# A change to a kernel

A Trainium2 kernel in Tile. Each change is traced through the code before it is run; then its result is given, and at the end why.

## The inputs

From the reference program:

~~~python
D_MODEL = 1024
BATCH = 1
SEQ = 1024
DEPTH = 2
CHUNK = 64
Q_BLOCK = 128
NORM_EPS = 1e-6
SB_HEADS = 8
SB_HEAD_DIM = 64
SB_WIDTH = SB_HEADS * SB_HEAD_DIM
POOL_WINDOWS = (2, 4, 8, 16)
POOL_GROUPS = len(POOL_WINDOWS)
POOL_WIDTH = D_MODEL - SB_WIDTH
POOL_GROUP_DIM = POOL_WIDTH // POOL_GROUPS
EVEN_IN_WIDTH = 3 * SB_WIDTH + POOL_WIDTH
EVEN_MIX_WIDTH = SB_WIDTH + POOL_WIDTH
GLA_HEADS = 4
GLA_KEY_WIDTH = D_MODEL // 2
GLA_VALUE_WIDTH = D_MODEL
GLA_KEY_DIM = GLA_KEY_WIDTH // GLA_HEADS
GLA_VALUE_DIM = GLA_VALUE_WIDTH // GLA_HEADS
GLA_GATE_RANK = 16
GLA_TAU = 16.0
ODD_IN_WIDTH = 2 * GLA_KEY_WIDTH + 2 * GLA_VALUE_WIDTH + GLA_GATE_RANK
FFN_HIDDEN = 2816
CONV_WIDTH = 3
N_EVEN = (DEPTH + 1) // 2
N_ODD = DEPTH // 2
kernel_name = "hybrid_stickbreak_pool_gla_convffn"
_drawn_inputs = setup_inputs
def setup_inputs(seed: int = 0) -> dict:
    key = jax.random.key(seed)
    ks = jax.random.split(key, 20)
    f32 = jnp.float32
    def nrm(k, shape, scale):
        return jax.random.normal(k, shape, f32) * scale
    return {
        "x": nrm(ks[0], (BATCH, SEQ, D_MODEL), 1.0),
        "mix_norm_even": 1.0 + nrm(ks[1], (N_EVEN, D_MODEL), 0.02),
        "w_in_even": nrm(ks[2], (N_EVEN, D_MODEL, EVEN_IN_WIDTH), D_MODEL ** -0.5),
        "sb_q_gain": 1.0 + nrm(ks[3], (N_EVEN, SB_HEAD_DIM), 0.02),
        "sb_k_gain": 1.0 + nrm(ks[4], (N_EVEN, SB_HEAD_DIM), 0.02),
        "pool_w": nrm(ks[5], (N_EVEN, POOL_GROUPS, POOL_GROUP_DIM, POOL_GROUP_DIM), POOL_GROUP_DIM ** -0.5),
        "pool_scale": 1.0 + nrm(ks[6], (N_EVEN, POOL_WIDTH), 0.1),
        "w_out_even": nrm(ks[7], (N_EVEN, EVEN_MIX_WIDTH, D_MODEL), EVEN_MIX_WIDTH ** -0.5),
        "mix_norm_odd": 1.0 + nrm(ks[8], (N_ODD, D_MODEL), 0.02),
        "w_in_odd": nrm(ks[9], (N_ODD, D_MODEL, ODD_IN_WIDTH), D_MODEL ** -0.5),
        "gla_w_a2": nrm(ks[10], (N_ODD, GLA_GATE_RANK, GLA_KEY_WIDTH), GLA_GATE_RANK ** -0.5),
        "gla_b_a": nrm(ks[11], (N_ODD, GLA_KEY_WIDTH), 0.01),
        "gla_o_gain": 1.0 + nrm(ks[12], (N_ODD, GLA_VALUE_DIM), 0.02),
        "w_out_odd": nrm(ks[13], (N_ODD, GLA_VALUE_WIDTH, D_MODEL), GLA_VALUE_WIDTH ** -0.5),
        "ffn_norm": 1.0 + nrm(ks[14], (DEPTH, D_MODEL), 0.02),
        "ffn_w_up": nrm(ks[15], (DEPTH, D_MODEL, 2 * FFN_HIDDEN), D_MODEL ** -0.5),
        "ffn_conv_w": nrm(ks[16], (DEPTH, CONV_WIDTH, 2 * FFN_HIDDEN), CONV_WIDTH ** -0.5),
        "ffn_conv_b": nrm(ks[17], (DEPTH, 2 * FFN_HIDDEN), 0.01),
        "ffn_w_down": nrm(ks[18], (DEPTH, FFN_HIDDEN, D_MODEL), FFN_HIDDEN ** -0.5),
    }
def setup_inputs(seed=0):
    import zlib
    import numpy as np
    out = dict(_drawn_inputs(seed))
    spreads = {}
    factors = {'mix_norm_even': 2.816,
     'sb_q_gain': 8.0,
     'sb_k_gain': 8.0,
     'mix_norm_odd': 3.473,
     'gla_b_a': 22.145,
     'gla_o_gain': 21.871,
     'ffn_norm': 2.878,
     'ffn_conv_b': 6.012}
    for name, (base, spread) in spreads.items():
        noise = np.random.default_rng([zlib.crc32(name.encode()), seed]).standard_normal(out[name].shape)
        drawn = base * np.exp(spread * noise) if base else spread * noise
        out[name] = __import__('jax').numpy.asarray(drawn.astype(out[name].dtype))
    for name, factor in factors.items():
        out[name] = (out[name] * factor).astype(out[name].dtype)
    return out
~~~

## The kernel

This version passes the check below. Parts that the changes do not touch are left out, as marked.

~~~python
import itertools
from contextlib import ExitStack
from types import SimpleNamespace
import numpy as np
import concourse.bass as bass
import concourse.tile as tile
from concourse import mybir
from concourse.masks import make_identity
from concourse._compat import with_exitstack
F32 = mybir.dt.float32
R32 = mybir.dt.float32r
AF = mybir.ActivationFunctionType
ALU = mybir.AluOpType
P = 128
T = 1024
D = 1024
KT = D // P
NT = T // P
EPS = 1e-6
MASK = 1e30
HEADS = 8
HD = 64
NPAIR = HEADS // 2
POOLG = 4
HALO = 16
GH = 4
GDK = 128
GDV = 256
RANK = 16
NCH = T // 64
TAU = 16.0
FH = 2816
FT = FH // P
FGROUP = 2
C_MIXE = 0
C_FFN0 = 8
C_MIXO = 16
C_FFN1 = 24
C_QG = 32
C_KG = 33
C_PS = 34
C_BA = 38
C_OG = 42
C_CONV = 44
NPAR = C_CONV + 2 * 4 * 2 * FT
# ... lines 46 to 68 left out
):
    nc = tc.nc
    V, S, G, PE = nc.vector, nc.scalar, nc.gpsimd, nc.tensor
    PSUM = bass.MemoryType.PSUM
    ctx.enter_context(tc.manual_schedule(engines={mybir.EngineType.PE}))
    const = ctx.enter_context(tc.tile_pool(name="const", bufs=1))
    wpool = ctx.enter_context(tc.tile_pool(name="wpool", bufs=2))
    hpool = ctx.enter_context(tc.tile_pool(name="hpool", bufs=16))
    small = ctx.enter_context(tc.tile_pool(name="small", bufs=2))
    xpool = ctx.enter_context(tc.tile_pool(name="xpool", bufs=11))
    psum = ctx.enter_context(tc.tile_pool(name="psum", bufs=1, space=PSUM))
    dram = ctx.enter_context(tc.tile_pool(name="dram", bufs=1, space=bass.MemoryType.DRAM))
    def slot(dtype, name):
        return xpool.tile([P, T], dtype, tag="x", name=name)
    turns = {}
    def share_out(**uses):
        turns.clear()
        turns.update({u: itertools.cycle(b) for u, b in uses.items()})
    def bank(tag):
        return psum.tile([P, 512], F32, tag=f"bank{next(turns[tag])}", name=tag)
    share_out(lin=(0, 1), z=(2, 3), t=(4, 5), d=(6, 7))
    HALVES = [slice(0, 512), slice(512, 1024)]
    ORDER = [0, 4, 1, 5, 2, 6, 3, 7]
    def load_split(src, pool=None, tags=("whi", "wlo", "wraw"), eng=None, nb=2, raw=None, parts=None,
                   fetched=None):
        srcs = src if isinstance(src, list) else [src]
        n = sum(a.free_size() for a in srcs)
        pool = pool or wpool
        if fetched is not None:
            raw = fetched
        elif raw is None:
            raw = (pool if len(tags) > 2 else wpool).tile([P, n], F32, tag=tags[2] if len(tags) > 2 else "wraw",
                                                      name="wraw", bufs=2 if "draw" in tags else 1)
        hi = pool.tile([P, n], R32, tag=tags[0], name="whi", bufs=nb)
        lo = pool.tile([P, n], R32, tag=tags[1], name="wlo", bufs=nb)
        def fetch(cs):
            if not isinstance(src, list):
                nc.sync.dma_start(raw[:, cs], src[:, cs])
                return
            c = 0
            for a in src:
                to = raw[:, c:c + a.free_size()]
                nc.sync.dma_start(to if len(a.shape) == 2 else to.rearrange("p (m k) -> p m k", k=a.shape[2]), a)
                c += a.free_size()
        def part(cs):
            if fetched is None:
                fetch(cs)
            S.copy(hi[:, cs], raw[:, cs])
            (eng or V).tensor_tensor(lo[:, cs], raw[:, cs], hi[:, cs].bitcast(F32), op=ALU.subtract)
        if parts is not None:
            parts.extend(lambda cs=cs: part(cs) for cs in HALVES)
        else:
            part(slice(0, n))
        return hi, lo
    def mm3(out, w, a, first, last):
        (wh, wl), (ah, al) = w, a
        n = len(out)
        for i in range(n):
            PE.matmul(out[i], wh, ah[i], start=first, stop=False)
        for i in range(n):
            PE.matmul(out[i], wh, al[i], start=False, stop=False)
        for i in range(n):
            PE.matmul(out[i], wl, ah[i], start=False, stop=last)
    def halves(t):
        return [t[:, cs] for cs in HALVES]
    def run(*gens):
        for g in gens:
            for _ in g:
                pass
    class Filler:
        def __init__(self):
            self.gens, self.debt = [], 0.0
        def add(self, *gens):
            self.gens += gens
# ... lines 143 to 176 left out
    def primed(gen, load):
        c = next(gen)
        load()
        yield c
        yield from gen
    def linear(src, h, evac, tag, ks=None, eng=None, late=None):
        w = load_split(src, eng=eng) if not isinstance(src, tuple) else src
        ks = ks or list(range(KT))
        ps = [bank(tag), bank(tag)]
        for n, k in enumerate(ks):
            sl = slice(k * P, (k + 1) * P)
            mm3(ps, (w[0][:, sl], w[1][:, sl]), (halves(h[k][0]), halves(h[k][1])),
                n == 0, n == len(ks) - 1)
            yield 1.3
        if late is not None:
            late.append(lambda: [evac(cs, p) for cs, p in zip(HALVES, ps)])
            return
        for cs, p in zip(HALVES, ps):
            evac(cs, p)
    def linear_h(src, h, evac, ks=None, eng=None, tag="lin"):
        w = load_split(src, eng=eng) if not isinstance(src, tuple) else src
        ks = ks or list(range(KT))
        for cs in HALVES:
            ps = bank(tag)
            for n, k in enumerate(ks):
                sl = slice(n * P, (n + 1) * P)
                mm3([ps], (w[0][:, sl], w[1][:, sl]), ([h[k][0][:, cs]], [h[k][1][:, cs]]),
                    n == 0, n == len(ks) - 1)
                yield 0.65
            evac(cs, ps)
    class Norm:
        def __init__(self, gain_col, acc_tile, sq_tile, add_eng=None):
            self.col, self.acc_tile, self.sq_tile = gain_col, acc_tile, sq_tile
            self.h, self.add_eng = [], add_eng
        def add(self, x, parts=None):
            k = len(self.h)
            hi = hpool.tile([P, T], R32, tag="h", name="h_hi")
            lo = hpool.tile([P, T], R32, tag="h", name="h_lo")
            g = pcol(self.col + k)
            for cs in parts or [slice(0, T)]:
                S.activation(hi[:, cs], x[:, cs], AF.Copy, scale=g)
                V.scalar_tensor_tensor(lo[:, cs], x[:, cs], g, hi[:, cs].bitcast(F32), op0=ALU.mult,
                                       op1=ALU.subtract)
            self.h.append((hi, lo))
            if k == 0:
                self.acc = self.acc_tile()
                S.activation(self.acc, x, AF.Square)
                return
            sq = self.sq_tile()
            S.activation(sq, x, AF.Square)
            (self.add_eng or (V if k == KT - 1 else G)).tensor_tensor(self.acc, self.acc, sq, op=ALU.add)
        def stats(self, tag):
            st = bank(tag)
            for j in range(NT):
                PE.matmul(st[:, 2 * j:2 * j + 2], self.acc[:, j * P:(j + 1) * P], ones[:, 0:2],
                          start=True, stop=True, skip_group_check=True)
            rt = small.tile([P, NT], F32, tag="rt", name="rt")
            S.activation(rt, st[:, 0:2 * NT].rearrange("p (j c) -> p j c", c=2)[:, :, 0],
                         AF.Sqrt, scale=1.0 / D, bias=epsc)
            V.reciprocal(rstd_tok, rt)
            self.dg = self.sq_tile()
            V.tensor_tensor(self.dg.rearrange("p (j m) -> p j m", m=P),
                            ident.unsqueeze(1).to_broadcast([P, NT, P]),
                            rstd_tok.unsqueeze(2).to_broadcast([P, NT, P]), op=ALU.mult)
        def spread(self, tags):
            for cs in HALVES:
                bc = bank(next(tags))
                PE.matmul(bc, ones, self.dg[:, cs], start=True, stop=True)
                S.copy(rstd_bc[:, cs], bc)
    class NormBlocks(Norm):
        def __init__(self, layer, gain_col, acc_tile, sq_tile):
            Norm.__init__(self, gain_col, acc_tile, sq_tile)
            self.layer, self.n = layer, 0
            self.b11, self.b12, self.b21, self.b22 = [], [], [], []
        def block(self, src, g=None):
            t = hpool.tile([P, T], R32, tag="h", name="blk")
            hi, lo = t[:, 0:512], t[:, 512:T]
            S.activation(hi, src, AF.Copy, scale=g)
            V.scalar_tensor_tensor(lo, src, g, hi.bitcast(F32), op0=ALU.mult, op1=ALU.subtract)
            return t
        def add(self, m, x):
            xs[m] = dram.tile([P, T], F32, tag=f"xs{self.layer}_{m}", name="xs")
            nc.sync.dma_start(xs[m], x)
            g = pcol(self.col + m)
            if m < KT // 2:
                self.b11.append(self.block(x[:, 0:512], g))
                self.b12.append(self.block(x[:, 512:T], g))
            else:
                self.b21.append(self.block(x[:, 0:512], g))
                self.b22.append(self.block(x[:, 512:T], g))
            self.n += 1
            sq = self.acc_tile() if self.n == 1 else self.sq_tile()
            S.activation(sq, x, AF.Square)
            if self.n == 1:
                self.part = sq
            elif self.n < KT - 1:
                G.dma_start(self.part, sq, accum_op=ALU.add)
            elif self.n == KT - 1:
                self.acc = sq
            else:
                V.tensor_tensor(self.acc, self.acc, sq, op=ALU.add)
                V.tensor_tensor(self.acc, self.acc, self.part, op=ALU.add)
            if m < KT // 2:
                S.activation(x, x, AF.Copy, scale=g)
    prm = const.tile([P, NPAR], F32, name="prm")
    nc.sync.dma_start(prm[:, 0:C_CONV], par[:, 0:C_CONV])
    cntc = const.tile([P, 4, 16], F32, name="cntc")
    ident = const.tile([P, P], F32, name="ident")
    make_identity(nc, ident)
    ones = const.tile([P, P], F32, name="ones")
    G.memset(ones, 1.0)
    epsc = const.tile([P, 1], F32, name="epsc")
    G.memset(epsc, EPS)
    ind2 = const.tile([P, 2], F32, name="ind2")
# ... lines 291 to 293 left out
    rstd_bc = const.tile([P, T], F32, name="rstd_bc")
    rstd_tok = const.tile([P, NT], F32, name="rstd_tok")
    nbig = const.tile([P, P], R32, name="nbig")
    later = const.tile([P, P], R32, name="later")
    def pcol(c):
        return prm[:, c:c + 1]
    ev = ExitStack()
    ep = ev.enter_context(tc.tile_pool(name="even", bufs=2, reuse_waits="tile"))
    def etile(tag, dtype=F32, n=T, bufs=2):
        return ep.tile([P, n], dtype, tag=tag, name=tag, bufs=bufs)
# ... lines 304 to 307 left out
    S.activation(nbig, ident, AF.Copy, scale=-MASK)
    norm = Norm(C_MIXE, lambda: slot(F32, "nacc"), lambda: etile("kl"), V)
# ... lines 310 to 353 left out
    loaded = {}
    def load(name, src, **kw):
        loaded[name] = load_split(src, **kw)
    def qk_prep(p, start=None, then=None):
        if start is not None:
            qg = slot(F32, "qg")
        else:
            pair = qd, kd = [[dram.tile([P, T], F32, tag=f"{n}{p}_{i}", name=n) for i in range(2)] for n in "qk"]
        sc = small.tile([P, 2, NT, 2], F32, tag="sc", name="sc")
        sqs = {}
        def square(i, cs, ps):
            sqs[i, cs.start] = sq = etile("sq", F32, 512, 2)
            S.activation(sq, ps, AF.Square)
        def stats(i):
            st = bank("t" if start is None else "d")
            for j in range(NT):
                sq = sqs[i, 512 * (j // 4)]
                PE.matmul(st[:, 2 * j:2 * j + 2], sq[:, (j % 4) * P:(j % 4 + 1) * P], ind2,
                          start=True, stop=True, skip_group_check=True)
            rb = rstd_tok.unsqueeze(2).to_broadcast([P, NT, 2])
            V.tensor_tensor(sc[:, i], st[:, 0:16].rearrange("p (j c) -> p j c", c=2), rb, op=ALU.mult)
            V.tensor_tensor(sc[:, i], sc[:, i], rb, op=ALU.mult)
        def q_evac(cs, ps):
            g = pcol(C_QG)
            if start is not None:
                S.activation(qg[:, cs], ps, AF.Copy, scale=g)
                square(0, cs, ps)
                return
            t = etile("hq", R32, T, 1)
            S.activation(t[:, 0:512], ps, AF.Copy, scale=g)
            V.scalar_tensor_tensor(t[:, 512:T], ps, g, t[:, 0:512].bitcast(F32), op0=ALU.mult, op1=ALU.subtract)
            square(0, cs, ps)
            for i in range(2):
                nc.sync.dma_start(qd[i][:, cs], t[:, HALVES[i]].bitcast(F32))
        kg = etile("kg", F32, T, 1)
        def k_evac(cs, ps):
            S.activation(kg[:, cs], ps, AF.Copy, scale=pcol(C_KG))
            square(1, cs, ps)
# ... lines 392 to 412 left out
        S.activation(sf, sf, AF.Sqrt, scale=1.0 / HD, bias=epsc)
        V.reciprocal(sf, sf)
        V.tensor_tensor(sc, sc, rstd_tok.unsqueeze(1).unsqueeze(3).to_broadcast([P, 2, NT, 2]), op=ALU.mult)
        qsc = small.tile([P, 2, NT * 2], F32, tag="qsc", name="qsc", bufs=3)
# ... lines 417 to 428 left out
        for i, cs in enumerate(HALVES):
# ... lines 430 to 457 left out
        for cs in parts:
# ... lines 459 to 496 left out
    def pool_out(g, late=False):
        ob = o_b[g]
        gh, gl = load_split(poolw[g], ep, ("gh", "gl"), nb=1, fetched=praw[g])
        if late:
            ph, pl = (hpool.tile([P, T], R32, tag="h", name=n) for n in ("ph", "pl"))
        else:
            ph, pl = (wpool.tile([P, T], R32, tag=t, name=n) for t, n in (("whi", "ph"), ("wlo", "pl")))
# ... lines 504 to 507 left out
        for cs in HALVES:
# ... lines 509 to 512 left out
        if not late:
            o_d[g] = dram.tile([P, T], F32, tag=f"ob{g}", name="ob")
# ... lines 515 to 517 left out
    first, last = [5, 6, 0, 1, 2, 7], [4, 3]
    def out_w(m):
        return [woe[m][:, P:6 * P], wol[0][:, m * P:(m + 1) * P]]
    def split_h(k):
        if k - NPAIR in o_d:
            return load_split(o_d[k - NPAIR], hpool, ("h", "h"), nb=16, eng=G)
        src = o_a[k] if k < NPAIR else o_b[k - NPAIR]
        mh = hpool.tile([P, T], R32, tag="h", name="mh")
        ml = hpool.tile([P, T], R32, tag="h", name="ml")
        S.copy(mh, src)
        V.tensor_sub(ml, src, mh.bitcast(F32))
        return mh, ml
# ... lines 530 to 563 left out
    def out_tile(m, w, both=False):
        x[m] = slot(F32, "x")
        nc.sync.dma_start(x[m], xT[m * P:(m + 1) * P, :])
        for css in [HALVES] if both else [[cs] for cs in HALVES]:
            pss = [bank("lin") for _ in css]
            for n, k in enumerate((0, 7, 6, 1, 2, 5)):
                sl = slice(first.index(k) * P, (first.index(k) + 1) * P)
                mm3(pss, (w[0][:, sl], w[1][:, sl]), [[t[:, cs] for cs in css] for t in mix[k]], n == 0, n == 5)
                yield 0.65 * len(css)
            for cs, ps in zip(css, pss):
                V.tensor_tensor(x[m][:, cs], x[m][:, cs], ps, op=ALU.add)
# ... lines 575 to 608 left out
        S.activation(z, z, AF.Sigmoid, scale=qsc[:, 0, col:col + 1])
    def weights(u):
        n, pt, z, first_ = u.n, u.pt, u.z, u.above is None
        if not first_:
            V.tensor_copy(pt[:, n:n + 1], u.above.pt[:, 0:1])
        pr = pt[:, 0:n][:, ::-1]
        V.tensor_tensor_scan(pr, pr, z[:, ::-1], 1.0 if first_ else u.above.pt[:, 0:1],
                             op0=ALU.mult, op1=ALU.bypass)
        u.bt = etile("bt", F32, 512, 2)
        V.tensor_tensor(u.bt[:, 0:n], z, pt[:, 1:n + 1], op=ALU.mult)
    def transpose(u):
# ... lines 620 to 623 left out
        at = u.grp["at"]
        if u.c not in at:
            at[u.c] = (ep.tile([P, 4, 256], R32, tag="ath", name="ath"),
                       ep.tile([P, 4, 256], R32, tag="atl", name="atl"))
# ... lines 628 to 632 left out
    def outputs(grp):
        p, a, g, at = grp["p"], grp["a"], grp["g"], grp["at"]
# ... lines 635 to 644 left out
        vl = small.tile([P, 256], F32, tag="ov", name="ov", bufs=1)
# ... lines 646 to 651 left out
        pss = [bank("lin"), bank("lin"), bank("t"), bank("t")]
# ... lines 653 to 658 left out
        for cs, ps in zip(HALVES, pss[0:2]):
            q_evac(cs, ps)
        for cs, ps in zip(HALVES, pss[2:4]):
# ... lines 662 to 674 left out
    share_out(lin=(0, 1), z=(2, 3, 6), t=(4, 5), d=(7,))
    def pool_pair(g, then):
        return [(pool_in(g, lambda: load(("x", g - 1), wxb[g - 1], eng=G)), 10.4), (pool_in(g - 1, then), 10.4)]
# ... lines 678 to 687 left out
    RATES = [0.915, 0.656, 0.822, 0.93, 0.975, 0.8, 0.743]
    F1, F2 = 0.442, 0.5
    FIX = 0
# ... lines 691 to 696 left out
    LAG = 2
    N = len(units)
    for s in range(-LAG, N):
# ... lines 700 to 728 left out
        fl.fill(rate * (1 - F1 - F2))
    w_last = load_split(out_w(KT - 1), ep, ("qs", "kh"))
    fl.drain()
    outputs(pend)
    mix[NPAIR - 1] = split_h(NPAIR - 1)
    run(out_tile(KT - 1, w_last))
    share_out(lin=(0, 1), z=(2, 3), t=(4, 5), d=(6, 7))
    xs = [None] * KT
    norm = NormBlocks(0, C_FFN0, lambda: slot(F32, "nacc"), lambda: slot(F32, "nsq"))
    ws = [load_split([woe[:, :, 0:P].rearrange("m p k -> p m k")]), load_split(wol[1])]
    ev.close()
    def add_tiles(ws, acts, tags, ms):
        n = len(ws)
        pss = {m: [bank(next(tags)), bank(next(tags))] for m in ms}
        for i, cs in enumerate(HALVES):
            for m in ms:
                sl = slice(m * P, (m + 1) * P)
                for k in range(n):
                    mm3([pss[m][i]], (ws[k][0][:, sl], ws[k][1][:, sl]),
                        ([acts[k][0][:, cs]], [acts[k][1][:, cs]]), k == 0, k == n - 1)
                V.tensor_tensor(x[m][:, cs], x[m][:, cs], pss[m][i], op=ALU.add)
    def accumulate(ws, acts, tags, after=None):
        for m in range(KT):
            add_tiles(ws, acts, tags, [m])
            if after is not None:
                after(m)
    def winograd(up, nm, wt, us, tm):
        T0, T1 = HALVES
        def ut(name, n=T, dtype=R32):
            return up.tile([P, n], dtype, name=name, tag=name)
        raw_g, s12, s34 = (ut(n, T, F32) for n in ("raw_g", "s12", "s34"))
        s12h, s12l, s34h, s34l, a22 = (ut(n) for n in ("s12h", "s12l", "s34h", "s34l", "a22"))
        A, raws = {}, {}
        def load_g(i):
            nc.sync.dma_start(raw_g, wt(i)[1])
        def load_a(i):
            raws[i] = wpool.tile([P, T], F32, tag="wraw", name="wraw", bufs=1)
            nc.sync.dma_start(raws[i], wt(i)[0])
        def load_s4(i):
            nc.sync.dma_start(s34[:, T1], wt(i)[0][:, T1])
        loads = (load_g, load_a, load_s4)
        def sums(i):
            V.tensor_tensor(s12[:, T0], raw_g[:, T0], raw_g[:, T1], op=ALU.add)
            V.tensor_tensor(s12[:, T1], raws[i][:, T0], s12[:, T0], op=ALU.subtract)
            G.dma_start(s34[:, T1], s12[:, T1], accum_op=ALU.add)
            V.tensor_tensor(s34[:, T0], raws[i][:, T0], raw_g[:, T0], op=ALU.subtract)
        def split_a11(i, to=None):
            A[i] = to or [wpool.tile([P, T], R32, tag=n, name=n) for n in ("whi", "wlo")]
            split(*A[i], raws[i])
        def split(hi, lo, src):
            S.copy(hi, src)
            V.tensor_sub(lo, src, hi.bitcast(F32))
        def split_s12():
            split(s12h, s12l, s12)
        def split_s34():
            split(s34h, s34l, s34)
        def split_a22():
            split(a22[:, T0], a22[:, T1], raw_g[:, T1])
        def prod(a, rt, ps, first=True):
            for k in range(4):
                sl = slice(k * P, (k + 1) * P)
                (wh, wl), (ah, al) = (a[0][:, sl], a[1][:, sl]), (rt[k][:, T0], rt[k][:, T1])
                for n, (w, m) in enumerate(((wh, ah), (wh, al), (wl, ah))):
                    PE.matmul(ps, w, m, start=first and k == 0 and n == 0, stop=k == 3 and n == 2,
                              skip_group_check=True)
        ngain = small.tile([P, 4], F32, tag="ngain", name="ngain", bufs=1)
        S.activation(ngain, prm[:, nm.col + 4:nm.col + 8], AF.Copy, scale=-1.0)
        rhs = {n: [None] * 4 for n in ("T1", "T2", "T3", "T4")}
        def rblock(n, k):
            if n == "T4" and k < 3:
                t = slot(R32, "T4")
            elif n == "T1":
                t = hpool.tile([P, T], R32, tag="h", name="blk")
            else:
                t = ut(f"{n}_{k}")
            src = {"T1": x[k][:, T0], "T3": x[k][:, T1], "T2": x[k + 4][:, T1], "T4": x[k + 4][:, T0]}[n]
            split(t[:, T0], t[:, T1], src)
            rhs[n][k] = t
        def rsums(k):
            lo_, hi_, g, ng = x[k], x[k + 4], pcol(nm.col + k + 4), ngain[:, k:k + 1]
            V.tensor_tensor(lo_[:, T0], lo_[:, T1], lo_[:, T0], op=ALU.subtract)
            V.scalar_tensor_tensor(lo_[:, T1], hi_[:, T1], g, lo_[:, T1], op0=ALU.mult, op1=ALU.subtract)
            V.scalar_tensor_tensor(hi_[:, T1], hi_[:, T1], ng, lo_[:, T0], op0=ALU.mult, op1=ALU.add)
            V.scalar_tensor_tensor(hi_[:, T0], hi_[:, T0], g, hi_[:, T1], op0=ALU.mult, op1=ALU.add)
        def scaled(dst, cs):
            V.tensor_tensor(dst, dst, rstd_bc[:, cs], op=ALU.mult)
        class Pair:
            def __init__(self, i):
                self.i = i
                tmp, self.ua, self.ug = tm[i % 2], us[2 * i % 3], us[(2 * i + 1) % 3]
                self.p1, self.u2, self.u3 = tmp[:, T0], tmp[:, T1], tmp[:, T0]
                self.A, self.B, self.C, self.D = (bank(t) for t in ("lin", "z", "t", "d"))
            def P1(self):
                self.ah, self.al = A.pop(self.i)
                prod((self.ah, self.al), nm.b11, self.A)
                S.copy(self.p1, self.A)
            def P5(self):
                prod((s12h[:, T0], s12l[:, T0]), rhs["T1"], self.B)
            def P6(self):
                prod((s12h[:, T1], s12l[:, T1]), rhs["T2"], self.A, False)
                S.copy(self.u2, self.A)
            def P2(self):
                prod((self.ah[:, T1], self.al[:, T1]), nm.b21, self.C)
                V.tensor_tensor(self.ua[:, T0], self.p1, self.C, op=ALU.add)
            def P7(self):
                prod((s34h[:, T0], s34l[:, T0]), rhs["T3"], self.A, False)
                S.copy(self.u3, self.A)
                V.tensor_tensor(self.ug[:, T1], self.u3, self.B, op=ALU.add)
            def P4(self):
                prod((a22[:, T0], a22[:, T1]), rhs["T4"], self.D)
            def D21(self):
                V.tensor_tensor(self.ug[:, T0], self.u3, self.D, op=ALU.add)
            def P3(self):
                prod((s34h[:, T1], s34l[:, T1]), nm.b22, self.B, False)
                V.tensor_tensor(self.ua[:, T1], self.u2, self.B, op=ALU.add)
        return SimpleNamespace(**{n: v for n, v in locals().items() if n in WNAMES.split()})
    WNAMES = 'load_g load_a load_s4 sums split split_a11 split_a22 split_s12 split_s34 rblock rsums scaled Pair raw_g s12 s34 s12h s12l s34h s34l'
    def ffn(layer, nm, after, ow, mixt, onward=None):
        ev = ExitStack()
        up = ev.enter_context(tc.tile_pool(name=f"up{layer}", bufs=1, reuse_waits="tile"))
        T0, T1 = HALVES
        def raw_a(i):
            raw = wpool.tile([P, T], F32, tag="wraw", name="wraw", bufs=1)
            nc.sync.dma_start(raw, wup[layer, i])
            hi = wpool.tile([P, T], R32, tag="whi", name="whi")
            lo = wpool.tile([P, T], R32, tag="wlo", name="wlo")
            S.copy(hi, raw)
            V.tensor_sub(lo, raw, hi.bitcast(F32))
            return raw, hi, lo
        us, tm = [], []
        w = winograd(up, nm, lambda i: (wup[layer, i], wup[layer, FT + i]), us, tm)
        sums, split, split_a11, split_a22 = w.sums, w.split, w.split_a11, w.split_a22
        split_s12, split_s34, load_g, load_a, load_s4 = w.split_s12, w.split_s34, w.load_g, w.load_a, w.load_s4
        rblock, rsums, scaled, Pair = w.rblock, w.rsums, w.scaled, w.Pair
        s12, s34, s12h, s12l, s34h, s34l = w.s12, w.s34, w.s12h, w.s12l, w.s34h, w.s34l
        loads = (load_g, load_a, load_s4)
        def conv(m, u, c):
            b = C_CONV + (layer * 2 * FT + m) * 4
            S.activation(c, u, AF.Identity, scale=pcol(b + 2), bias=pcol(b + 3))
            V.scalar_tensor_tensor(c[:, 1:], u[:, :T - 1], pcol(b + 1), c[:, 1:],
                                   op0=ALU.mult, op1=ALU.add)
            V.scalar_tensor_tensor(c[:, 2:], u[:, :T - 2], pcol(b), c[:, 2:],
                                   op0=ALU.mult, op1=ALU.add)
        AHEAD = 3
        first = []
        for i, hl, raw, tag in ((0, (s12h, s12l), s12, "lin"), (FT, (s34h, s34l), s34, "z")):
            nc.sync.dma_start(raw, wup[layer, i])
            split(*hl, raw)
            first.append((hl, [bank(tag), bank(tag)]))
        def plain_tile(w, ps, n):
            k = ORDER[n]
            rt = (nm.b11[k], nm.b12[k]) if k < 4 else (nm.b21[k - 4], nm.b22[k - 4])
            sl = slice(k * P, (k + 1) * P)
            mm3(ps, (w[0][:, sl], w[1][:, sl]), ([t[:, T0] for t in rt], [t[:, T1] for t in rt]),
                n == 0, n == KT - 1)
        def first_tile(n):
            for w, ps in first:
                plain_tile(w, ps, n)
        def plain(i, tags, amid=None):
            w, ps = raw_a(i)[1:], [bank(t) for t in tags]
            for n in range(KT):
                plain_tile(w, ps, n)
                if n == 4 and amid is not None:
                    amid()
            return ps
        otags = itertools.cycle("td")
        add_tiles(ow, mixt, otags, ORDER[:AHEAD])
        for n, m in enumerate(ORDER):
            if n >= AHEAD:
                add_tiles(ow, mixt, otags, [m])
            nm.add(m, x[m])
            if n >= AHEAD:
                first_tile(n - AHEAD)
        for k in range(4):
            rsums(k)
            for n in ("T4", "T2", "T3"):
                rblock(n, k)
        for n in range(KT - AHEAD, KT):
            first_tile(n)
        nm.stats("t")
        ps = plain(1, "td", lambda: nm.spread(iter("dt")))
        def evacuate(ps):
            us.append(slot(F32, "u"))
            for cs, b in zip(HALVES, ps):
                V.tensor_tensor(us[-1][:, cs], b, rstd_bc[:, cs], op=ALU.mult)
        for b in [b for _, b in first] + [ps]:
            evacuate(b)
        ps = plain(FT + 1, ("lin", "z"))
        for k in range(4):
            rblock("T1", k)
        for ld in loads:
            ld(2)
        split_a22()
        sums(2)
        split_a11(2)
        split_s12()
        split_s34()
        tm += [slot(F32, "tm") for _ in range(2)]
        cs_ = [slot(F32, "c") for _ in range(3)]
        acts = []
        down = []
        def first_down():
            for f, raw in ((0, s12), (1, s34)):
                w = load_split(wdn[layer, f])
                nc.sync.dma_start(raw, acts[f])
                t = [hpool.tile([P, T], R32, tag="h", name="act") for g in ("ahi", "alo")]
                S.copy(t[0], raw)
                V.tensor_sub(t[1], raw, t[0].bitcast(F32))
                down.append((w, t))
        for i in range(FT):
            nx = i + 1 < FT
# ... lines 940 to 946 left out
            else:
                further = i + 2 < FT
                if i == 2:
                    p = Pair(i)
                    p.P1()
                ua, ug = p.ua, p.ug
# ... lines 953 to 991 left out
            act = dram.tile([P, T], F32, tag=f"act{layer}_{i}", name="act")
# ... lines 993 to 997 left out
        ev.close()
        ev = ExitStack()
        dn = ev.enter_context(tc.tile_pool(name=f"dn{layer}", bufs=2, reuse_waits="tile"))
        tags = itertools.cycle(("lin", "z", "t", "d"))
        f = 0
        for gi, n in enumerate(DGROUPS):
            last = gi == len(DGROUPS) - 1
            ws, hl = [], []
            for _ in range(n):
                if gi == 0:
                    w, t = down[f]
                else:
                    w = load_split(wdn[layer, f], dn, ("dhi", "dlo", "draw"), nb=6)
                    a32 = dn.tile([P, T], F32, tag="a32", name="a32")
                    nc.sync.dma_start(a32, acts[f])
                    if last:
                        t = [wpool.tile([P, T], R32, tag=g, name="act") for g in ("whi", "wlo")]
                    else:
                        t = [hpool.tile([P, T], R32, tag="h", name="act") for g in ("ahi", "alo")]
                    S.copy(t[0], a32)
                    G.tensor_tensor(t[1], a32, t[0].bitcast(F32), op=ALU.subtract)
                ws.append(w)
                hl.append(t)
                f += 1
            if last and onward is not None:
                then = onward(lambda src: load_split(src, dn, ("dhi", "dlo", "draw"), nb=6))
                accumulate(ws, hl, itertools.cycle(("z", "t", "d")),
                           lambda m: (after(m), next(then) if m >= 3 else None))
                for c in range(2):
                    raw = dn.tile([P, wov0.shape[2]], F32, tag="draw", name="draw", bufs=2)
                    ahead.append(load_split(wov0[c], raw=raw))
                run(then)
            else:
                accumulate(ws, hl, tags, after if last else None)
        ev.close()
    DGROUPS = [2, 3, 3, 3, 3, 3, 3, 2]
    n0 = norm
    norm = Norm(C_MIXO, lambda: slot(F32, "nacc"), lambda: slot(F32, "nsq"), V)
    n0.sq_tile = lambda: slot(F32, "ndg")
    late = []
    ahead = []
    k32s = {}
    def onward(load):
        return linear(load(wok[0]), norm.h, lambda cs, ps: V.tensor_tensor(
            k32s[0][:, cs], ps, rstd_bc[:, cs], op=ALU.mult), "lin",
            late=late)
    norm.sq_tile = lambda: slot(F32, "nsq")
    ffn(0, n0, lambda m: norm.add(x[m], HALVES if m == KT - 1 else None), ws, [mix[k] for k in last], onward)
    ev = ExitStack()
    op = ev.enter_context(tc.tile_pool(name="odd", bufs=1, reuse_waits="tile"))
    h = norm.h
    def t32(name, shape=(P, T)):
        return op.tile(list(shape), F32, tag="t32", name=name, bufs=3)
    alow = op.tile([P, T], R32, name="alow")
    w2s = op.tile([P, GH * GDK], R32, name="w2s")
    gate, qhl, vhl, sr = {}, {}, {}, {}
    atok = small.tile([P, NT, RANK], F32, tag="atok", name="atok", bufs=1)
    def k_proj(hd, **kw):
        k32 = k32s[hd] = t32("k32")
        yield from linear(wok[hd], h, lambda cs, ps: V.tensor_tensor(
            k32[:, cs], ps, rstd_bc[:, cs], op=ALU.mult), "lin", **kw)
    def q_proj(hd):
        q32 = t32("q32")
        yield from linear(woq[hd], h, lambda cs, ps: V.scalar_tensor_tensor(
            q32[:, cs], ps, GDK ** -0.5, rstd_bc[:, cs], op0=ALU.mult, op1=ALU.mult), "z")
        qh = op.tile([P, T], R32, tag="qh", name="qh")
        ql = op.tile([P, T], R32, tag="ql", name="ql")
        S.copy(qh, q32)
        V.tensor_sub(ql, q32, qh.bitcast(F32))
        qhl[hd] = (qh, ql)
    def r_proj(hd, f):
        r32 = slot(F32, "r32")
        yield from linear(wor[2 * hd + f], h, lambda cs, ps: V.tensor_tensor(
            r32[:, cs], ps, rstd_bc[:, cs], op=ALU.mult), ("lin", "z")[f])
        S.activation(r32, r32, AF.Silu)
        sr[hd, f] = r32
    def r_proj_h(hd, f):
        r32 = sr[hd, f] = slot(F32, "r32")
        def evac(cs, ps):
            V.tensor_tensor(r32[:, cs], ps, rstd_bc[:, cs], op=ALU.mult)
            S.activation(r32[:, cs], r32[:, cs], AF.Silu)
        yield from linear_h(wor[2 * hd + f], h, evac, tag="z")
    def v_proj(hd, wt=None):
        n = GDV + (RANK if hd == 0 else 0)
        wt = wt or [load_split(wov[hd - 1][c]) for c in range(2)]
        vh = [op.tile([P, 4, GDV], R32, tag="vm", name="vh", bufs=4) for _ in range(2)]
        vl = [op.tile([P, 4, GDV], R32, tag="vm", name="vl", bufs=4) for _ in range(2)]
        vhl[hd] = (vh, vl)
        for j in range(NT):
            ps = bank("td"[j % 2] if hd == 0 else "tz"[j % 2])
            ts_ = slice(j * P, (j + 1) * P)
            for k in range(KT):
                wh, wl = wt[k // 4]
                sl = slice((k % 4) * n, (k % 4 + 1) * n)
                PE.matmul(ps[:, 0:n], h[k][0][:, ts_], wh[:, sl], start=k == 0, stop=False)
                PE.matmul(ps[:, 0:n], h[k][0][:, ts_], wl[:, sl], start=False, stop=False)
                PE.matmul(ps[:, 0:n], h[k][1][:, ts_], wh[:, sl], start=False, stop=k == KT - 1)
            yield 2.6
            rs = rstd_tok[:, j:j + 1]
            dh, dl = vh[j // 4][:, j % 4], vl[j // 4][:, j % 4]
            S.activation(dh, ps[:, 0:GDV], AF.Copy, scale=rs)
            V.scalar_tensor_tensor(dl, ps[:, 0:GDV], rs, dh.bitcast(F32), op0=ALU.mult, op1=ALU.subtract)
            if hd == 0:
                S.activation(atok[:, j], ps[:, GDV:n], AF.Copy, scale=rs)
# ... lines 1102 to 1113 left out
        for jh, cs in enumerate(HALVES):
# ... lines 1115 to 1120 left out
    def gates(hd):
        ba = pcol(C_BA + hd)
        l1, l2 = t32("l1"), t32("l2")
        for i, cs in enumerate(HALVES):
            gp = bank("lin")
            PE.matmul(gp, w2s[:, hd * GDK:(hd + 1) * GDK], alow[:, cs], start=True, stop=True)
            S.activation(l1[:, cs], gp, AF.Abs, bias=ba)
            V.tensor_scalar(l2[:, cs], gp, ba, 0.0, op0=ALU.add, op1=ALU.min)
        S.activation(l1, l1, AF.Sigmoid)
        S.activation(l1, l1, AF.Ln)
        yield
        lv = l1.rearrange("p (c t) -> p c t", t=64)
        mv = l2.rearrange("p (c t) -> p c t", t=64)
        dec = small.tile([P, NCH], F32, tag="dec", name="dec")
        V.tensor_tensor(dec, lv[:, :, 0], mv[:, :, 0], op=ALU.add)
        V.tensor_tensor(lv[:, :, 0:63], lv[:, :, 1:64], mv[:, :, 1:64], op=ALU.add)
        G.memset(lv[:, :, 63:64], 0.0)
        for c in range(NCH):
            rev = lv[:, c, ::-1]
            V.tensor_tensor_scan(rev, ones[:, 0:64], rev, 0.0, op0=ALU.mult, op1=ALU.add)
        V.tensor_tensor(dec, dec, lv[:, :, 0], op=ALU.add)
        S.activation(l1, l1, AF.Exp, scale=1.0 / TAU)
        S.activation(dec, dec, AF.Exp, scale=1.0 / TAU)
        gate[hd] = (l1, dec)
    def keys(hd):
        k32, (e, _) = k32s[hd], gate[hd]
        V.tensor_tensor(k32, k32, e, op=ALU.mult)
        kdh = op.tile([P, NT, GDK], R32, tag="kdh", name="kdh")
        kdl = op.tile([P, NT, GDK], R32, tag="kdl", name="kdl")
        for jh in range(2):
            tp = bank("td"[jh])
            for jj in range(4):
                j = 4 * jh + jj
                PE.transpose(tp[:, jj * P:(jj + 1) * P], k32[:, j * P:(j + 1) * P], ident)
            dh = kdh[:, 4 * jh:4 * jh + 4].rearrange("p j d -> p (j d)")
            dl = kdl[:, 4 * jh:4 * jh + 4].rearrange("p j d -> p (j d)")
            S.copy(dh, tp)
            V.tensor_sub(dl, tp, dh.bitcast(F32))
        return kdh, kdl
    def recur(hd, kd, fl, us):
# ... lines 1161 to 1163 left out
        ss = small.tile([P, NT], F32, tag="ss", name="ss")
        st_prev = None
        todo = None
        def read(j, sh, sl_):
            po = bank("t")
            ts_ = slice(j * P, (j + 1) * P)
            shf, slf = sh.rearrange("p a d -> p (a d)"), sl_.rearrange("p a d -> p (a d)")
            PE.matmul(po, qh[:, ts_], shf, start=True, stop=False)
            PE.matmul(po, ql[:, ts_], shf, start=False, stop=False)
            PE.matmul(po, qh[:, ts_], slf, start=False, stop=True)
            oj = oraw[j // 4][:, j % 4]
            S.copy(oj[0:64], po[0:64, 0:GDV])
            S.copy(oj[64:128], po[64:128, GDV:512])
            jk = small.tile([P, GDV], F32, tag="ov", name="junk", bufs=1)
            S.activation(jk, oj, AF.Square, accum_out=ss[:, j:j + 1])
        for j in range(NT):
            sh = op.tile([P, 2, GDV], R32, tag="sh", name="sh", bufs=2)
            sl_ = op.tile([P, 2, GDV], R32, tag="sl", name="sl", bufs=2)
            for half in range(2):
# ... lines 1183 to 1189 left out
                st = op.tile([P, GDV], F32, tag="state", name="state", bufs=2)
# ... lines 1191 to 1205 left out
    def gated(hd, oraw, ss, pool=None, tag="vm", nb=4):
        S.activation(ss, ss, AF.Sqrt, scale=1.0 / GDV, bias=epsc)
        V.reciprocal(ss, ss)
        for j in range(NT):
            oj = oraw[j // 4][:, j % 4]
            if j < NT // 2:
                S.activation(oj, oj, AF.Copy, scale=ss[:, j:j + 1])
            else:
                G.tensor_scalar(oj, oj, ss[:, j:j + 1], 0.0, op0=ALU.mult, op1=ALU.add)
        mixt = []
        for f in range(2):
            mixt.append([(pool or op).tile([P, T], R32, tag=tag, name=n, bufs=nb) for n in ("mh", "ml")])
        for jh, cs in enumerate(HALVES):
            yield mixt
            tps = [bank("t"), bank("d")]
            for jj in range(4):
                for f in range(2):
                    PE.transpose(tps[f][:, jj * P:(jj + 1) * P], oraw[jh][:, jj, f * P:(f + 1) * P], ident)
            for f in range(2):
                r = sr[hd, f]
                V.scalar_tensor_tensor(r[:, cs], tps[f], pcol(C_OG + f), r[:, cs],
                                       op0=ALU.mult, op1=ALU.mult)
                S.copy(mixt[f][0][:, cs], r[:, cs])
                V.tensor_sub(mixt[f][1][:, cs], r[:, cs], mixt[f][0][:, cs].bitcast(F32))
    def out_weights(hd):
        return [load_split(woo[2 * hd]), load_split(woo[2 * hd + 1], op, ("dhi", "dlo"), nb=1)]
    k32s[0] = t32("k32")
# ... lines 1233 to 1244 left out
    for _ in range(3):
        next(q)
    run(g)
    for _ in range(3):
        next(q)
    run(gates(0))
    run(q, r_proj(0, 0))
    rr = r_proj(0, 1)
    for _ in range(4):
# ... lines 1254 to 1257 left out
    for hd in range(GH):
# ... lines 1259 to 1261 left out
        if hd < GH - 1:
            q = q_proj(hd + 1)
            if hd:
                run(r_proj(hd, 1), k_proj(hd + 1))
            else:
                for _ in range(4):
                    next(q)
            g = gated(hd, oraw, ss)
            mixt = next(g)
            run(g)
            gt = gates(hd + 1)
            next(gt)
            run(q)
            accumulate(out_weights(hd), mixt, itertools.cycle(("t", "d", "lin", "z")),
                       lambda m: run(gt) if m == 2 else None)
            kd = keys(hd + 1)
            run(v_proj(hd + 1))
        else:
            r = r_proj_h(hd, 1)
            for _ in range(KT + 1):
                next(r)
            g = gated(hd, oraw, ss, hpool, "h", 16)
            mixt = next(g)
            next(g)
            run(r, g)
            ow = [load_split(woo[2 * hd]), load_split(woo[2 * hd + 1])]
    ev.close()
    nnorm = NormBlocks(1, C_FFN1, lambda: slot(F32, "nacc"), lambda: slot(F32, "nsq"))
    ffn(1, nnorm, lambda m: [nc.sync.dma_start(yT[m * P:(m + 1) * P, cs], x[m][:, cs]) for cs in HALVES],
        ow, mixt)
def _tiles(w):
    k, m = w.shape
    return np.ascontiguousarray(
        w.reshape(k // P, P, m // P, P).transpose(2, 1, 0, 3).reshape(m // P, P, k))
def _vtiles(w):
    k, m = w.shape
    return np.ascontiguousarray(
        w.reshape(2, 4, P, m // 256, 256).transpose(3, 0, 2, 1, 4).reshape(m // 256, 2, P, 1024))
def _cols(v):
    return v.reshape(-1, P).T
def kernel(**inputs):
    import concourse.bacc as _bacc
# ... lines 1304 to 1309 left out
    par = np.concatenate(
        [
            _cols(a["mix_norm_even"][0]), _cols(a["ffn_norm"][0]),
            _cols(a["mix_norm_odd"][0]), _cols(a["ffn_norm"][1]),
            np.tile(a["sb_q_gain"][0], 2)[:, None], np.tile(a["sb_k_gain"][0], 2)[:, None],
# ... lines 1315 to 1328 left out
        "wov0": v0, "wov": _vtiles(wio[:, 1280:2048]), "wor": _tiles(wio[:, 2048:3072]),
# ... lines 1330 to 1336 left out
    args = [nc.dram_tensor(k, v.shape, _mybir.dt.from_np(v.dtype), kind="ExternalInput").ap()
            for k, v in arrays.items()]
    out = nc.dram_tensor("out_yT", (D, T), _mybir.dt.from_np(np.dtype("float32")), kind="ExternalOutput").ap()
# ... lines 1340 to 1344 left out
~~~

## The check

Each version is built for the chip and then run in the instruction-level simulator with its race detector on. The run must end, and the outputs must be finite and agree with the reference within bounds. A version can fail by a data race, a semaphore race, a deadlock, NaN or inf, wrong values, a read of memory that it has not written, or a refusal by the build. The simulator fills memory that was never written with NaN and refuses most reads of bytes that still belong to an earlier tile. Tile gives a tile its slot at its first write; tiles of one tag take their slots in the order in which the code first writes them, while other ready work may be reordered; a deadlock over slots is found when the kernel is built.

## Change 1, to the kernel above

~~~diff
--- before.py
+++ after.py
@@ -214,9 +214,10 @@
             lo = hpool.tile([P, T], R32, tag="h", name="h_lo")
             g = pcol(self.col + k)
             for cs in parts or [slice(0, T)]:
-                S.activation(hi[:, cs], x[:, cs], AF.Copy, scale=g)
-                V.scalar_tensor_tensor(lo[:, cs], x[:, cs], g, hi[:, cs].bitcast(F32), op0=ALU.mult,
-                                       op1=ALU.subtract)
+                a = S.activation(hi[:, cs], x[:, cs], AF.Copy, scale=g)
+                b = V.scalar_tensor_tensor(lo[:, cs], x[:, cs], g, hi[:, cs].bitcast(F32), op0=ALU.mult,
+                                           op1=ALU.subtract)
+            self.last = a.ins, b.ins
             self.h.append((hi, lo))
             if k == 0:
                 self.acc = self.acc_tile()
@@ -225,6 +226,11 @@
             sq = self.sq_tile()
             S.activation(sq, x, AF.Square)
             (self.add_eng or (V if k == KT - 1 else G)).tensor_tensor(self.acc, self.acc, sq, op=ALU.add)
+        def behind(self):
+            st = ExitStack()
+            for ins in self.last:
+                st.enter_context(tc.issue_after(ins))
+            return st
         def stats(self, tag):
             st = bank(tag)
             for j in range(NT):
@@ -251,8 +257,9 @@
         def block(self, src, g=None):
             t = hpool.tile([P, T], R32, tag="h", name="blk")
             hi, lo = t[:, 0:512], t[:, 512:T]
-            S.activation(hi, src, AF.Copy, scale=g)
-            V.scalar_tensor_tensor(lo, src, g, hi.bitcast(F32), op0=ALU.mult, op1=ALU.subtract)
+            a = S.activation(hi, src, AF.Copy, scale=g)
+            b = V.scalar_tensor_tensor(lo, src, g, hi.bitcast(F32), op0=ALU.mult, op1=ALU.subtract)
+            self.last = a.ins, b.ins
             return t
         def add(self, m, x):
             xs[m] = dram.tile([P, T], F32, tag=f"xs{self.layer}_{m}", name="xs")
@@ -737,6 +744,7 @@
     norm = NormBlocks(0, C_FFN0, lambda: slot(F32, "nacc"), lambda: slot(F32, "nsq"))
     ws = [load_split([woe[:, :, 0:P].rearrange("m p k -> p m k")]), load_split(wol[1])]
     ev.close()
+    added = {}
     def add_tiles(ws, acts, tags, ms):
         n = len(ws)
         pss = {m: [bank(next(tags)), bank(next(tags))] for m in ms}
@@ -746,7 +754,7 @@
                 for k in range(n):
                     mm3([pss[m][i]], (ws[k][0][:, sl], ws[k][1][:, sl]),
                         ([acts[k][0][:, cs]], [acts[k][1][:, cs]]), k == 0, k == n - 1)
-                V.tensor_tensor(x[m][:, cs], x[m][:, cs], pss[m][i], op=ALU.add)
+                added[m] = V.tensor_tensor(x[m][:, cs], x[m][:, cs], pss[m][i], op=ALU.add).ins
     def accumulate(ws, acts, tags, after=None):
         for m in range(KT):
             add_tiles(ws, acts, tags, [m])
@@ -842,7 +850,7 @@
                 prod((s34h[:, T1], s34l[:, T1]), nm.b22, self.B, False)
                 V.tensor_tensor(self.ua[:, T1], self.u2, self.B, op=ALU.add)
         return SimpleNamespace(**{n: v for n, v in locals().items() if n in WNAMES.split()})
-    WNAMES = 'load_g load_a load_s4 sums split split_a11 split_a22 split_s12 split_s34 rblock rsums scaled Pair raw_g s12 s34 s12h s12l s34h s34l'
+    WNAMES = 'load_g load_a load_s4 sums split split_a11 split_a22 split_s12 split_s34 rblock rsums scaled Pair raw_g s12 s34 s12h s12l s34h s34l a22'
     def ffn(layer, nm, after, ow, mixt, onward=None):
         ev = ExitStack()
         up = ev.enter_context(tc.tile_pool(name=f"up{layer}", bufs=1, reuse_waits="tile"))
@@ -918,11 +926,12 @@
             rblock("T1", k)
         for ld in loads:
             ld(2)
-        split_a22()
-        sums(2)
-        split_a11(2)
-        split_s12()
-        split_s34()
+        with nm.behind():
+            split_a22()
+            sums(2)
+            split_a11(2)
+            split_s12()
+            split_s34()
         tm += [slot(F32, "tm") for _ in range(2)]
         cs_ = [slot(F32, "c") for _ in range(3)]
         acts = []
@@ -1023,9 +1032,10 @@
                 then = onward(lambda src: load_split(src, dn, ("dhi", "dlo", "draw"), nb=6))
                 accumulate(ws, hl, itertools.cycle(("z", "t", "d")),
                            lambda m: (after(m), next(then) if m >= 3 else None))
-                for c in range(2):
-                    raw = dn.tile([P, wov0.shape[2]], F32, tag="draw", name="draw", bufs=2)
-                    ahead.append(load_split(wov0[c], raw=raw))
+                with norm.behind():
+                    for c in range(2):
+                        raw = dn.tile([P, wov0.shape[2]], F32, tag="draw", name="draw", bufs=2)
+                        ahead.append(load_split(wov0[c], raw=raw))
                 run(then)
             else:
                 accumulate(ws, hl, tags, after if last else None)
@@ -1272,8 +1282,12 @@
             gt = gates(hd + 1)
             next(gt)
             run(q)
-            accumulate(out_weights(hd), mixt, itertools.cycle(("t", "d", "lin", "z")),
-                       lambda m: run(gt) if m == 2 else None)
+            ow = out_weights(hd)
+            def scans(m):
+                if m == 2:
+                    with tc.issue_after(added[m]):
+                        run(gt)
+            accumulate(ow, mixt, itertools.cycle(("t", "d", "lin", "z")), scans)
             kd = keys(hd + 1)
             run(v_proj(hd + 1))
         else:
~~~

### Trace

1. The hunks, in order.
- `Norm.add`: keeps the handles `a`, `b` of the ScalarE copy into `hi` and the VectorE op into `lo`; `self.last` is set after the loop. Tag "h", 16 slots.
- `Norm.behind`: new; opens `tc.issue_after` for both handles.
- `NormBlocks.block`: the same recording, tag "h".
- `added = {}` and `add_tiles`: records the VectorE add into `x[m][:, cs]`.
- `WNAMES`: gains `a22`.
- `ffn`: `split_a22` to `split_s34` go under `nm.behind()`; tiles `a22`, `s12`, `s34`, their hi/lo pairs, tags "whi", "wlo", "wraw".
- `ffn`, last group: the two `wov0` loads go under `norm.behind()`; tags "draw", "whi", "wlo".
- Head loop: `out_weights` is bound to `ow`; `run(gt)` goes under `tc.issue_after(added[2])`.

2. No operand, shape, pool size or PSUM bank changes, and no block is removed. `issue_after(ins)` adds a NoSync edge to `ins` from each instruction the block traces on the engine of `ins`. The data waits remain Tile's, so the open questions are names, loops among the edges and slot order.

3. Names. Is `self.last` set before each `behind()`?
- `nm.behind()`: `nm` is a `NormBlocks`, and `nm.add(m, x[m])` has run for all eight entries of `ORDER`, each calling `block` twice. The last is m = 7, so `last` is the pair that writes `b22[3]` from `x[7][:, 512:T]`.
- `norm.behind()` stands under `last and onward is not None`, true only for layer 0. There `norm` is `Norm(C_MIXO, ...)`, rebound before `ffn(0, ...)`. `accumulate` has called `after(m)` = `norm.add(x[m], ...)` for m = 0..7. For m = 7 `parts` is `HALVES`, so `a`, `b` hold the second trip, columns 512:1024 of `h[7]`.
- `added` is bound before `add_tiles` is first called. `a22` is a local of `winograd`, so the namespace takes it; no printed line reads `w.a22`.
- `ow` in heads 0..2 is consumed by `accumulate` at once; head 3 rebinds it with `ow = [load_split(woo[2 * hd]), ...]` before `ffn(1, ..., ow, mixt)`.
Every name is bound at its first use.

4. First block, edges. ScalarE: four `S.copy` (into `a22[:, T0]`, `whi`, `s12h`, `s34h`) follow the anchor `a`. VectorE: four `tensor_sub` and three `tensor_tensor` of `sums(2)` follow `b`. `G.dma_start(s34[:, T1], s12[:, T1], accum_op=ALU.add)` is on GpSimd and gets no edge; it reads `s12[:, T1]`, written by the second op of `sums`, and writes what `load_s4` wrote, so data edges order it.

5. Can the anchor of step 4 depend on something inside the block? It reads `x[7]`, written by `add_tiles(ow, mixt, otags, [7])`, and `pcol(self.col + 7)`, and it takes the 16th "h" tile of `nm`. That slot is released by a reader of an older "h" tile, such as `mixt`, whose matmuls are traced in `add_tiles` before `nm.add(7, ...)`. All of this precedes the block in the trace, and the block writes no "h" tile. The edge points backwards and closes no loop.

6. How much was already implied? `s12` was read by `split(*hl, raw)` and `s12h` by `first_tile(7)`, whose `plain_tile` has k = `ORDER[7]` = 7 and reads `nm.b22[3]`. So the writes into `s12h`, `s12l`, `s34h`, `s34l` already came after both anchors. `split_a11(2)` reads the single "wraw" slot, loaded after `raw_a(FT + 1)`, with two "whi" slots: `ow[0]`, `ow[1]`, `raw_a(1)`, `raw_a(23)`, then `A[2]`. `A[2]` needs the slot of `raw_a(1)`, freed by `plain(1, ...)` at n = 7, again a reader of `b22[3]`. Only `split_a22` and the ops of `sums(2)` into `s12` and `s34[:, T0]` can be newly held, and their readers (`P4`, `split_s12`, `split_s34`, and for `s12` also later ops of `sums(2)` itself) come later in the trace, `P4` in lines left out.

7. Second block, slots. Does holding the `wov0` splits starve the anchor? "draw" has 2 slots. The last group has n = 2 (f = 20, 21), each `load_split(wdn...)` taking one, then `onward` takes one for `wok[0]`: `linear(load(wok[0]), ...)` evaluates `load` at the call. Each is released after its own copy and subtract, which lie outside the block. The two `raw` tiles for c = 0, 1 take slots after these. Their `nc.sync.dma_start` is on the Sync queue and gets no edge.

8. The split targets are "whi"/"wlo" in `wpool` with `nb=2`. Both slots of each tag hold the last group's `act` pairs, read by the matmuls of `accumulate` up to m = 7. The anchor reads `x[7][:, 512:1024]`, written by the add after those matmuls. So the slots free at the last matmul of m = 7, second half; the add follows, then the anchor, then the held copies. The anchor's own needs are `x[7]` and "h" slots 15 and 16 of `norm.h`. The older "h" tiles are the `act` pairs of groups up to gi = 6, released by their own `accumulate`. Neither need passes through "whi", "wlo" or "draw" of the block.

9. TensorE runs in trace order under `manual_schedule`. `next(then)` runs for m = 3..7, five trips, k = 0..4, reading `h[0..4]`; `run(then)` does k = 5, 6, 7 and reads `h[7]`, written by the anchors. None of these matmuls reads `ahead`; its consumer `v_proj(0, ...)` is called in lines left out, after `ffn` returns. TensorE never stands in front of work that the anchors need.

10. Third block. `add_tiles(ws, acts, tags, [2])` writes `added[2]` twice, and the second-half add remains; `after(2)` runs right behind it, so the handle is this head's, not a stale one from `ffn`. After the `yield`, `gates` traces on VectorE: the add into `dec`, the add into `lv[:, :, 0:63]`, 16 scans (`NCH` = 1024 / 64) and the last add into `dec`. These 19 ops now follow the anchor. `G.memset(lv[:, :, 63:64], 0.0)` and the two `Exp` activations get no edge and stay tied by their accesses to `l1` and `dec`.

11. Does the add of m = 2 need a slot that the held ops release? "t32" has 3 slots, and the held ops release `l2`. For hd ≥ 1 the first writes are `k32` (`k_proj`), `l1`, `l2`, then `q32`: `q = q_proj(hd + 1)` has not advanced until `run(q)`, and its first write is the `evac`. That makes four "t32" tiles. `k32` and `l1` live until `keys(hd + 1)`, so `q32` can only take the slot of `l2`, whose last reader is `V.tensor_tensor(lv[:, :, 0:63], lv[:, :, 1:64], mv[:, :, 1:64], ...)`. For hd = 0 the writer of `k32s[1]` is in lines left out; `keys(1)` reads it at the same place.

12. Follow that chain, for hd = 1. The `q32` evacuation waits for the release of `l2`, which now waits for `added[2]`. The tag cycle ("t", "d", "lin", "z") gives two banks per tile: m = 0 takes "t" and "d", m = 1 takes "lin" and "z", m = 2 takes "t" and "d". The "z" use cycles over banks 2 and 3, each tag with `bufs=1`, and `q_proj` holds both through `ps = [bank(tag), bank(tag)]`. The m = 1 second-half matmuls need one of them, released only by the `q32` evacuation. The m = 2 matmuls stand behind those in TensorE's fixed order, and `added[2]` reads their result. The loop is closed: `added[2]`, matmuls m = 2, matmuls m = 1, "z" bank, `q32` evacuation, "t32" slot, `mv` readers, `added[2]`. Without the edge the two `mv` readers were ready after `Ln` and could be moved ahead, freeing `l2`; the edge removes that freedom.

13. Is the count of three right? `t32` passes `bufs=3`. `k_proj` runs under `if hd:` before `gated`, `next(gt)` writes both `l1` and `l2` before its `yield`, and `gate[hd] = (l1, dec)` keeps `l1` for `keys`. Three tiles are live when `q32` is first written.

14. Weighing. The first two blocks add backward edges whose anchors need no slot that the block releases (steps 5 to 9). The third block puts the last readers of `l2` behind an add that needs that slot freed, on printed lines for hd = 1 and 2 and on every schedule. A deadlock over slots is found at build, before any value is computed, so it should be met first. The forecast is a deadlock.

Verdict before the run: it deadlocks (chance of passing: 10 in 100).

### Result

The version deadlocked.

~~~text
DeadlockException: Deadlock detected!
Tile q32_9952 (needed by I-10067, InstTensorScalarPtr from kernel.py::1071) is waiting for a slot of tag 't32' of pool 'odd' (bufs=3); all of that tag's slots are held by k32_9747, l1_10031, l2_10032.
Tile z_10102 (needed by I-10110, InstMatmult from kernel.py::127) is waiting for a slot of tag 'bank2' of pool 'psum' (bufs=1); all of that tag's slots are held by z_9959.
Tile wraw_10507 (needed by I-10510, InstDMACopy from kernel.py::106) is waiting for a slot of tag 'wraw' (without tag= or offset=, a tile's tag is its name) of pool 'wpool' (bufs=1); all of that tag's slots are held by wraw_10259.
Tile whi_10260 (needed by I-10263, InstTensorCopy from kernel.py::116) is waiting for a slot of tag 'whi' (without tag= or offset=, a tile's tag is its name) of pool 'wpool' (bufs=2); all of that tag's slots are held by whi_10074, whi_10254.
If the tiles on a line above must be live at the same time, raise bufs= for their tag or give some of them another tag.
  line 1354, in kernel: with _tile.TileContext(nc, schedule_with_timeline_sim=True) as tc:
~~~

## Trying a fix

Step 12 found this loop. Here `q32_9952` is older than `l1_10031`, so the head is hd = 0, where `q` advances four times first. `z_10102` waits on bank2, held by `z_9959`. The repair must leave both readers of `l2_10032` outside the block.

~~~diff
--- before.py
+++ after.py
@@ -1139,5 +1139,4 @@
         S.activation(l1, l1, AF.Sigmoid)
         S.activation(l1, l1, AF.Ln)
-        yield
         lv = l1.rearrange("p (c t) -> p c t", t=64)
         mv = l2.rearrange("p (c t) -> p c t", t=64)
@@ -1145,4 +1144,5 @@
         V.tensor_tensor(dec, lv[:, :, 0], mv[:, :, 0], op=ALU.add)
         V.tensor_tensor(lv[:, :, 0:63], lv[:, :, 1:64], mv[:, :, 1:64], op=ALU.add)
+        yield
         G.memset(lv[:, :, 63:64], 0.0)
         for c in range(NCH):
~~~

Both `mv` readers are now traced by `next(gt)`, free of the edge, so `l2` is released for `q32` before any matmul of `accumulate`. The 16 scans and the last add into `dec` stay behind `added[2]`; they release no slot that the add needs. `dec` is written earlier, in one of its two slots, whose older tile served a past head. No space is added. The remaining risk is a second loop in left-out lines. Chance of passing: 90 in 100.

The patched version passed the check.

The run confirms that freeing both `mv` adds ends this deadlock; the patched version was not run on a chip. It cures the fault, giving up the hold on those two adds; 17 VectorE ops stay held. "must leave both readers" is too strong: the message also names another tag for some of the tiles. "before any matmul" is only independence from them. "served a past head" fails for `gates(1)`: its second `dec` slot is unused.

## Why change 1 failed

The rule comes from the code and the message: while all slots of its tag are held, a tile gets none until some holder's last use has run, here a read, so the use that would free the slot must not be put behind work that needs it. The kernel before the change had the same four "t32" tiles. There the two adds on `mv` had no edge to `added[2]` and could be moved ahead of it.

On a chip. The build stops while the instructions are being ordered, so no program exists and nothing reaches a chip.

The trace in hindsight. Steps 11 and 12 decided it and hold. Step 12 follows hd = 1, while the stall comes one head earlier. Step 11 says `q` "has not advanced until `run(q)`" of hd ≥ 1; at hd = 0 it advances four trips, but its `evac` still falls in `run(q)`. There the writer of `k32s[1]` is left out, and the message shows `k32_9747` holding the third slot.

Step 9 placed `v_proj(0, ...)` in left-out lines, and step 6 did so for `P4`. The patched version keeps both `behind()` blocks, which supports steps 5 to 9 in the simulator.

To carry over. When `tc.issue_after` delays a block of instructions, list the tiles whose last uses lie in that block or depend on it, count the live tiles of their tag against `bufs`, and check whether the anchor depends, through data, another slot such as a PSUM bank, or an engine's fixed order, on a tile that waits for one of those slots.
